# A change to a kernel

A Trainium2 kernel in Tile. Each change is traced through the code before it is run; then its result is given, and at the end why.

## The inputs

From the reference program:

~~~python
D_MODEL = 1024
BATCH = 1
SEQ = 2048
DEPTH = 1
DEC_BATCH = 1
DEC_SEQ = 512
PAST_LEN = 128
HEAD_DIM = 64
A_HEADS = 8
A_WIDTH = A_HEADS * HEAD_DIM
B_HEADS = 4
B_QK_WIDTH = 2 * B_HEADS * HEAD_DIM
B_WIDTH = B_HEADS * 2 * HEAD_DIM
D_MIX = A_WIDTH + B_WIDTH
IN_SPLITS = (A_WIDTH, A_WIDTH, A_WIDTH, A_WIDTH, B_QK_WIDTH, B_QK_WIDTH, B_WIDTH, B_WIDTH)
D_IN_PROJ = A_WIDTH * 4 + B_QK_WIDTH * 2 + B_WIDTH * 2
DILATED_PATTERNS = ((128, 1), (512, 4), (2048, 16))
BAND_BLOCK = 64
DENSE_Q_BLOCK = 128
ROPE_THETA = 500000.0
ROPE_DIM = HEAD_DIM // 4
NORM_EPS = 1e-6
MASK_VALUE = -1e30
kernel_name = "hybrid_dilated_diff_encoder"
_drawn_inputs = setup_inputs
def setup_inputs(seed: int = 0) -> dict:
    key = jax.random.key(seed)
    ks = jax.random.split(key, 16)
    f32 = jnp.float32
    return {
        "x_prompt": jax.random.normal(ks[0], (BATCH, SEQ, D_MODEL), f32),
        "x_sample": jax.random.normal(ks[1], (DEC_BATCH, DEC_SEQ, D_MODEL), f32),
        "c_prompt": jax.random.normal(ks[2], (BATCH, D_MODEL), f32),
        "c_sample": jax.random.normal(ks[3], (DEC_BATCH, D_MODEL), f32),
        "w_in": jax.random.normal(ks[4], (DEPTH, D_MODEL, D_IN_PROJ), f32) * D_MODEL ** -0.5,
        "w_out": jax.random.normal(ks[5], (DEPTH, D_MIX, D_MODEL), f32) * D_MIX ** -0.5,
        "g_pre": 1.0 + 0.02 * jax.random.normal(ks[6], (DEPTH, D_MODEL), f32),
        "g_post": 1.0 + 0.02 * jax.random.normal(ks[7], (DEPTH, D_MODEL), f32),
        "w_ada": jax.random.normal(ks[8], (DEPTH, D_MODEL, 3 * D_MODEL), f32) * (0.5 * D_MODEL ** -0.5),
        "b_ada": 0.01 * jax.random.normal(ks[9], (DEPTH, 3 * D_MODEL), f32),
        "lam_q1": 0.1 * jax.random.normal(ks[10], (DEPTH, HEAD_DIM), f32),
        "lam_k1": 0.1 * jax.random.normal(ks[11], (DEPTH, HEAD_DIM), f32),
        "lam_q2": 0.1 * jax.random.normal(ks[12], (DEPTH, HEAD_DIM), f32),
        "lam_k2": 0.1 * jax.random.normal(ks[13], (DEPTH, HEAD_DIM), f32),
        "g_sub": 1.0 + 0.02 * jax.random.normal(ks[14], (DEPTH, 2 * HEAD_DIM), f32),
    }
def setup_inputs(seed=0):
    import zlib
    import numpy as np
    out = dict(_drawn_inputs(seed))
    spreads = {}
    factors = {'g_pre': 6.734,
     'g_post': 8.0,
     'b_ada': 3.918,
     'lam_q1': 8.0,
     'lam_q2': 3.569,
     'g_sub': 8.0}
    for name, (base, spread) in spreads.items():
        noise = np.random.default_rng([zlib.crc32(name.encode()), seed]).standard_normal(out[name].shape)
        drawn = base * np.exp(spread * noise) if base else spread * noise
        out[name] = __import__('jax').numpy.asarray(drawn.astype(out[name].dtype))
    for name, factor in factors.items():
        out[name] = (out[name] * factor).astype(out[name].dtype)
    return out
~~~

## The kernel

This version passes the check below.

~~~python
import math
from contextlib import ExitStack
import concourse.bass as bass
import concourse.tile as tile
from concourse import mybir
from concourse._compat import with_exitstack
F32 = mybir.dt.float32
F32R = mybir.dt.float32r
F16 = mybir.dt.float16
BF16 = mybir.dt.bfloat16
I32 = mybir.dt.int32
AF = mybir.ActivationFunctionType
ALU = mybir.AluOpType
AX = mybir.AxisListType
PSUM = bass.MemoryType.PSUM
DRAM = bass.MemoryType.DRAM
P = 128
D = 1024
KT = 8
EPS = 1e-6
BIG = 2.0 ** 60
LN2 = math.log(2.0)
OFF = [1, 0, 0]
MCF = [2.5, 2.5]
MCA = [1, 1]
PPB, HLB, WPB, HB = 5, 4, 4, 2
AQ = 1
LEAD = [0, 0, 0, 0]
OPC = [0, 20, 24, 24, 30]
ORDER = (0, 4, 1, 5, 2, 6, 3, 7)
@with_exitstack
def hybrid_kernel(ctx, tc, x_p, x_s, w_in, w_ada, w_out, cvec, cols, lamv, gsub,
                  tab, m23, m1, ident, out_p, out_s):
    nc = tc.nc
    X = {"p": x_p, "s": x_s}
    OUT = {"p": out_p, "s": out_s}
    SQ = {r: X[r].shape[0] for r in "ps"}
    NSB = {r: SQ[r] // 512 for r in "ps"}
    TAB0 = {"p": 0, "s": SQ["p"] // P}
    RI = {"p": 0, "s": 1}
    ROWS = {r: NSB[r] > 1 for r in "ps"}
    SMAX = max(SQ.values())
    NU = len(ORDER)
    NTM = SMAX // P
    const = ctx.enter_context(tc.tile_pool(name="const", bufs=1))
    big = ctx.enter_context(tc.tile_pool(name="big", bufs=1))
    kv = ctx.enter_context(tc.tile_pool(name="kv", bufs=2))
    qp = ctx.enter_context(tc.tile_pool(name="qp", bufs=2))
    ev = ctx.enter_context(tc.tile_pool(name="ev", bufs=2))
    pp = ctx.enter_context(tc.tile_pool(name="pp", bufs=PPB))
    hl = ctx.enter_context(tc.tile_pool(name="hl", bufs=HLB))
    at = ctx.enter_context(tc.tile_pool(name="at", bufs=1))
    tn = ctx.enter_context(tc.tile_pool(name="tn", bufs=6))
    stack_wp = ctx.enter_context(ExitStack())
    wp = stack_wp.enter_context(tc.tile_pool(name="wp", bufs=WPB))
    dr = ctx.enter_context(tc.tile_pool(name="dr", bufs=1, space=DRAM))
    at_buf = at.tile([P, 12288], F16, tag="at", name="at")
    at_n = {3: 0, 2: 0}
    def at_pair(n, *dims):
        i = at_n[n]
        at_n[n] = (i + 1) % n
        w = 12288 // n // 2
        out = []
        for x in range(2):
            t = at_buf[:, (2 * i + x) * w:(2 * i + x) * w + math.prod(dims)]
            names = "abc"[:len(dims)]
            out.append(t.rearrange(f"p ({' '.join(names)}) -> p {' '.join(names)}",
                                   **dict(zip(names[1:], dims[1:]))))
        return out
    PS = {}
    def psum(sw, sc, pj, pv):
        if PS:
            PS["stack"].close()
        st = PS["stack"] = ctx.enter_context(ExitStack())
        PS["w"] = sw
        for tag, n in (("sc", sc), ("pj", pj), ("pv", pv)):
            PS[tag] = st.enter_context(tc.tile_pool(name=f"ps_{tag}{sw}", bufs=n, space=PSUM))
    def PT(shape, tag):
        return T(PS[tag], shape, F32, tag)
    psum(512, 3, 3, 2)
    uid = [0]
    def nm(s):
        uid[0] += 1
        return f"{s}_{uid[0]}"
    RARE = ("p2", "g2", "g3", "G", "E", "S", "mg", "ag")
    def T(pool, shape, dt, tag, **kw):
        if tag in RARE:
            kw = {"bufs": 2}
        return pool.tile(shape, dt, tag=tag, name=nm(tag), **kw)
    def C(shape, dt, name):
        return const.tile(shape, dt, tag=name, name=name)
    mm = nc.tensor.matmul
    act = nc.scalar.activation
    V = nc.vector
    def smul(out, in_, s):
        V.tensor_scalar_mul(out, in_, s)
    id_sb = C([P, P], F32, "id_sb")
    nc.sync.dma_start(id_sb, ident)
    cc = C([P, KT, 2], F32, "cc")
    nc.sync.dma_start(cc, cvec)
    cols_sb = C([P, 42], F32, "cols")
    nc.sync.dma_start(cols_sb, cols)
    tab_sb = C([P, tab.shape[1], 32], F32, "tab_sb")
    nc.sync.dma_start(tab_sb, tab)
    gsub_sb = C([P, 1], F32, "gsub_sb")
    nc.sync.dma_start(gsub_sb, gsub)
    lam_sb = T(hl, [P, 4, 64], F32, "hl")
    nc.sync.dma_start(lam_sb, lamv.partition_broadcast(P))
    EPS_T = EPS
    mhalf = C([P, 1], F32, "mhalf")
    nc.gpsimd.memset(mhalf, -0.5)
    h_dram = {(r, c): dr.tile([P, 2, KT, 512], F16, tag=f"h{r}{c}", name=f"h{r}{c}")
              for r in "ps" for c in range(NSB[r])}
    y_dram = {r: [dr.tile([P, KT, 512], F32, tag=f"y{r}{c}", name=f"y{r}{c}") for c in range(NSB[r])]
              for r in "ps"}
    gg_dram = dr.tile([KT, 2, P], F32, tag="gg", name="gg")
    vb = {r: [dr.tile([4, SQ[r] // 4 + 32, 256], F16, tag=f"vb{r}{i}", name=f"vb{r}{i}") for i in range(2)]
          for r in "ps"}
    lt = T(pp, [P, 64], F32, "pp")
    ld = C([P, 2], F32, "ld")
    for i in range(2):
        V.tensor_tensor_reduce(lt, lam_sb[:, 2 * i, :], lam_sb[:, 2 * i + 1, :], 1.0, 0.0,
                               ALU.mult, ALU.add, ld[:, i:i + 1])
    le = C([P, 2], F32, "le")
    act(le, ld, AF.Exp)
    lam = C([P, 1], F32, "lam")
    V.scalar_tensor_tensor(lam, le[:, 0:1], 0.8 - 0.6, le[:, 1:2], op0=ALU.add, op1=ALU.subtract)
    nlam = C([P, 1], F32, "nlam")
    smul(nlam, lam, -1.0)
    lp1 = C([P, 1], F32, "lp1")
    V.scalar_tensor_tensor(lp1, lam, 0.0, nlam, op0=ALU.add, op1=ALU.max)
    V.tensor_scalar_add(lp1, lp1, 1.0)
    sigc = C([P, 1], F32, "sigc")
    V.reciprocal(sigc, lp1)
    smul(sigc, sigc, 2.0 ** 13)
    def pow2(e_out, inv_out, src, name):
        g = T(tn, [P, 1], F32, "p2")
        V.tensor_scalar_max(g, src, 1e-30)
        V.tensor_scalar(e_out.bitcast(I32), g.bitcast(I32), 0x7F800000, None, op0=ALU.bitwise_and)
        V.tensor_scalar(inv_out.bitcast(I32), e_out.bitcast(I32), 0x7F800000, None, op0=ALU.bitwise_xor)
    one_sb = C([1, P], F32, "one_sb")
    nc.gpsimd.memset(one_sb, 1.0)
    def allmax(col, tag="pv"):
        tp = PT([P, 512], tag)
        nc.tensor.transpose(tp[0:1, 0:P], col, id_sb)
        m = T(tn, [1, 1], F32, "am1")
        V.reduce_max(m, tp[0:1, 0:P], axis=AX.X)
        bc = PT([P, 512], tag)
        mm(bc[:, 0:1], lhsT=one_sb, rhs=m, start=True, stop=True)
        return bc[:, 0:1]
    RAW = {}
    def raw_load(n):
        raw = T(big, [P, KT, 512], F32, "raw", bufs=1)
        nc.sync.dma_start(raw, w_in[ORDER[n]])
        RAW[n] = raw
    th = C([P, KT, 2], F32, "cth")
    act(th, cc, AF.Tanh, scale=0.5)
    smul(cc, cc, 0.5)
    V.scalar_tensor_tensor(cc, th, 1.0, cc, op0=ALU.add, op1=ALU.mult)
    def silu_c():
        scp = T(ev, [P, KT, 32], F32, "tk")
        nc.gpsimd.memset(scp, 0.0)
        nc.gpsimd.tensor_copy(scp[:, :, 0:2], cc)
        return scp
    def ada(ps, wa, scp, b0):
        pr = PT([P, 512], "pj")
        for half in range(2):
            for t in range(4):
                mm(pr[32 * t:32 * t + 32, :], lhsT=scp[:, 4 * half + t, :], rhs=wa[4 * half + t],
                   start=half == 0, stop=half == 1)
        md = T(hl, [P, 512], F32, "hl")
        act(md, pr, AF.Copy)
        for q in range(4):
            mm(ps[:, b0 + q, :], lhsT=md[:, q * P:(q + 1) * P], rhs=cols_sb[:, 40:42], start=True, stop=True)
    mod = C([P, 16, 2], F32, "mod")
    gs, sh, ish = {}, {}, {}
    def modulation():
        ps = PT([P, 16, 2], "pv")
        scp = silu_c()
        was = []
        for n in range(4):
            if n < 2:
                t = T(big, [P, KT, 512], F32, "h", bufs=HB)
                halves = t[:, 0:4], t[:, 4:8]
            elif n == 2:
                halves = [T(kv, [P, KT // 2, 512], F32, "K") for _ in range(2)]
            else:
                halves = [T(wp, [P, KT // 2, 512], F32, "w") for _ in range(2)]
            for h, wh in enumerate(halves):
                nc.sync.dma_start(wh, w_ada[n][:, 4 * h:4 * h + 4])
            was.append([wh[:, k, :] for wh in halves for k in range(4)])
        yield
        for n, wa in enumerate(was):
            ada(ps, wa, scp, 4 * n)
        yield
        V.tensor_tensor(mod, ps, cols_sb[:, 0:16, None].to_broadcast([P, 16, 2]), op=ALU.add)
        for r in "ps":
            i = RI[r]
            gs[r] = C([P, KT], F32, f"gs{r}")
            sh[r] = C([P, KT], F32, f"sh{r}")
            ish[r] = C([P, 1], F32, f"ish{r}")
            V.scalar_tensor_tensor(gs[r], mod[:, 8:16, i], 1.0, cols_sb[:, 24:32], op0=ALU.add, op1=ALU.mult)
            g2 = T(tn, [P, 2], F32, "g2")
            V.tensor_reduce(g2[:, 0:1], gs[r], axis=AX.X, op=ALU.max, apply_absolute_value=True)
            V.tensor_reduce(g2[:, 1:2], mod[:, 0:8, i], axis=AX.X, op=ALU.max, apply_absolute_value=True)
            G = T(tn, [P, 1], F32, "G")
            V.tensor_add(G, g2[:, 0:1], g2[:, 1:2])
            E = T(tn, [P, 1], F32, "E")
            S = T(tn, [P, 1], F32, "S")
            pow2(E, S, allmax(G, "pj"), f"h{r}")
            smul(ish[r], E, 2.0 ** -8)
            smul(S, S, 2.0 ** 7)
            smul(sh[r], mod[:, 0:8, i], S)
            smul(gs[r], gs[r], S)
    gcol = C([P, KT, 2], F32, "gcol")
    def gate_half(n):
        wa = T(big, [P, KT, 512], F32, "raw", bufs=1)
        nc.sync.dma_start(wa, w_ada[4 + n])
        yield 0.0
        ps = PT([P, 4, 2], "pv")
        ada(ps, [wa[:, k, :] for k in range(KT)], silu_c(), 0)
        yield 2.5
        f = slice(4 * n, 4 * n + 4)
        V.tensor_tensor(gcol[:, f], ps, cols_sb[:, 16 + 4 * n:20 + 4 * n, None].to_broadcast([P, 4, 2]), op=ALU.add)
        V.tensor_tensor(gcol[:, f], gcol[:, f], cols_sb[:, 32 + 4 * n:36 + 4 * n, None].to_broadcast([P, 4, 2]),
                        op=ALU.mult)
        yield 0.0
        if n == 1:
            gT = PT([16, P], "pv")
            nc.tensor.transpose(gT, gcol.rearrange("p k r -> p (k r)"), id_sb)
            gs16 = T(ev, [16, P], F32, "o")
            act(gs16, gT, AF.Copy)
            nc.sync.dma_start(gg_dram.rearrange("k r i -> (k r) i"), gs16)
        yield 0.0
    isw = C([P, 8], F32, "isw")
    W = {}
    WS = {}
    def raw_scale(n):
        g, raw = ORDER[n], RAW[n]
        mg = T(tn, [P, 8], F32, "mg")
        for q in range(KT):
            V.tensor_reduce(mg[:, q:q + 1], raw[:, q, :], axis=AX.X, op=ALU.max, apply_absolute_value=True)
            yield 0.0
        ag = T(tn, [P, 1], F32, "ag")
        V.reduce_max(ag, mg, axis=AX.X)
        E = T(tn, [P, 1], F32, "E")
        S = C([P, 1], F32, f"wS{g}")
        pow2(E, S, allmax(ag), f"w{g}")
        smul(isw[:, g:g + 1], E, 2.0 ** -13)
        smul(S, S, 2.0 ** 12)
        WS[n] = S
        yield 0.0
    def raw_split(n, i):
        g, raw, S = ORDER[n], RAW[n], WS[n]
        w = T(wp, [P, KT, 2, 256], F16, "w")
        W[g, ("wqg", "wkv")[i]] = w
        for q in range(4):
            src = raw[:, 2 * q:2 * q + 2, 256 * i:256 * i + 256]
            dst = w[:, 2 * q:2 * q + 2]
            act(dst[:, :, 0, :], src, AF.Copy, scale=S)
            V.scalar_tensor_tensor(dst[:, :, 1, :], src, S, dst[:, :, 0, :], op0=ALU.mult, op1=ALU.subtract)
            yield 0.0
    U = {}
    def unit_scalars(r, g):
        u = {}
        s = T(tn, [P, 8], F32, "us", bufs=3)
        iS = s[:, 0:1]
        V.tensor_mul(iS, ish[r], isw[:, g:g + 1])
        u["nsc"] = s[:, 1:2]
        V.tensor_scalar(s[:, 1:2], iS, iS, -(2.0 ** 35), op0=ALU.mult, op1=ALU.mult)
        V.tensor_scalar_min(s[:, 1:2], s[:, 1:2], -(2.0 ** -60))
        u["sc"] = s[:, 2:3]
        smul(s[:, 2:3], s[:, 1:2], -1.0)
        u["hg"] = s[:, 3:4]
        smul(s[:, 3:4], iS, 0.5)
        if g >= 4:
            kap = s[:, 4:5]
            V.tensor_scalar(kap, lp1, iS, 2.0 ** 5, op0=ALU.mult, op1=ALU.mult)
            u["k2"] = s[:, 5:6]
            V.tensor_scalar(s[:, 5:6], kap, kap, 1.0 / 128, op0=ALU.mult, op1=ALU.mult)
            u["kb"] = s[:, 6:7]
            V.tensor_scalar(s[:, 6:7], kap, s[:, 3:4], 1.0 - (0.8 - 0.6), op0=ALU.mult, op1=ALU.mult)
        else:
            u["ca"] = s[:, 4:5]
            V.tensor_scalar(s[:, 4:5], iS, s[:, 3:4], 2.0 ** 4, op0=ALU.mult, op1=ALU.mult)
            rs = s[:, 5:6]
            V.reciprocal(rs, s[:, 2:3])
            smul(s[:, 1:2], s[:, 1:2], 2.0 * LN2)
            m0, m9 = (0, 992) if r == "p" else (480 - 32 * (SQ[r] // P - 1), 480 + SQ[r] // 4)
            mk = T(qp, [P, m9 - m0 + 768], BF16, "mask" + r, bufs=1)
            for src, dst in ((m23[:, m0:m9], mk[:, 0:m9 - m0]), (m1.rearrange("p a b -> p (a b)"), mk[:, m9 - m0:])):
                t = T(pp, [P, 1024], F32, "pp")[:, 0:src.shape[1]]
                nc.sync.dma_start(t, src)
                V.tensor_scalar(dst, t, rs, 0.5, op0=ALU.mult, op1=ALU.mult)
            u["m23"], u["m0"] = mk[:, 0:m9 - m0], m0
            u["m1"] = mk[:, m9 - m0:].rearrange("p (a b) -> p a b", a=3)
        U[r, g].update(u)
    HT = {}
    def rsqrt_mean(ss, scale):
        v = T(tn, [P, 1], F32, "rv")
        V.tensor_scalar(v, ss, scale, EPS, op0=ALU.mult, op1=ALU.add)
        o = T(tn, [P, 1], F32, "ro")
        nc.gpsimd.tensor_tensor(o, v, mhalf, op=ALU.pow)
        return o
    def spill_h(r, c):
        nc.sync.dma_start(h_dram[r, c], HT[r, c])
    def load_h(r, c):
        hT = T(big, [P, 2, KT, 512], F16, "h", bufs=HB)
        for q in range(4):
            nc.sync.dma_start(hT[:, q // 2, 4 * (q % 2):4 * (q % 2) + 4, :],
                              h_dram[r, c][:, q // 2, 4 * (q % 2):4 * (q % 2) + 4, :])
        HT[r, c] = hT
    def norm_x(r, c):
        xv = X[r].rearrange("(c p j) d -> c p j d", p=P, j=4)
        xs = []
        for j in range(4):
            xt = T(pp, [P, D], F32, "pp")
            nc.sync.dma_start(xt, xv[c, :, j, :])
            ss = T(tn, [P, 1], F32, "ss")
            jk = T(hl, [P, D], BF16, "hl")
            act(jk, xt, AF.Square, accum_out=ss)
            smul(xt, xt, rsqrt_mean(ss, 1.0 / D))
            xs.append(xt)
            yield 0.05
        XN[r, c] = xs
    XN = {}
    def make_h(r, c):
        yield from norm_x(r, c)
        xs = XN[r, c]
        hT = T(big, [P, 2, KT, 512], F16, "h", bufs=HB)
        HT[r, c] = hT
        for k in range(KT):
            tp = PT([P, 4, P], "sc")
            for j in range(4):
                nc.tensor.transpose(tp[:, j, :], xs[j][:, k * P:(k + 1) * P], id_sb)
            yield 0.7
            h32 = T(hl, [P, 512], F32, "hl")
            act(h32, tp, AF.Identity, scale=gs[r][:, k:k + 1], bias=sh[r][:, k:k + 1])
            V.tensor_copy(hT[:, 0, k, :], h32)
            V.tensor_sub(hT[:, 1, k, :], h32, hT[:, 0, k, :])
            yield 0.05
        spill_h(r, c)
    def first_h(r):
        for _ in norm_x(r, 0):
            pass
        xs = XN[r, 0]
        xT = [T(kv, [P, 4, 512], F32, "V") for _ in range(2)]
        for j in range(4):
            for h in range(2):
                tp = PT([P, 4, P], "sc")
                for k in range(4):
                    nc.tensor.transpose(tp[:, k, :], xs[j][:, (4 * h + k) * P:(4 * h + k + 1) * P], id_sb)
                act(xT[h][:, :, j * P:(j + 1) * P], tp, AF.Copy)
        yield
        hT = T(big, [P, 2, KT, 512], F16, "h", bufs=HB)
        HT[r, 0] = hT
        for k in range(KT):
            xk = xT[k // 4][:, k % 4, :]
            act(hT[:, 0, k, :], xk, AF.Identity, scale=gs[r][:, k:k + 1], bias=sh[r][:, k:k + 1])
            V.tensor_scalar(xk, xk, gs[r][:, k:k + 1], sh[r][:, k:k + 1], op0=ALU.mult, op1=ALU.add)
            V.tensor_sub(hT[:, 1, k, :], xk, hT[:, 0, k, :])
        spill_h(r, 0)
        yield
    TERMS = ((0, 0), (0, 1), (1, 0))
    def rope(q32, t0):
        x = q32[:, :, :, 0:16]
        cs = tab_sb[:, t0:t0 + 2, None, 0:16].to_broadcast([P, 2, 2, 16])
        sn = tab_sb[:, t0:t0 + 2, None, 16:24].to_broadcast([P, 2, 2, 8])
        sp = tab_sb[:, t0:t0 + 2, None, 24:32].to_broadcast([P, 2, 2, 8])
        t1 = T(ev, [P, 2, 2, 16], F32, "rp1")
        t2 = T(ev, [P, 2, 2, 16], F32, "rp2")
        nc.gpsimd.tensor_mul(t1, x, cs)
        nc.gpsimd.tensor_mul(t2[:, :, :, 0:8], x[:, :, :, 8:16], sn)
        nc.gpsimd.tensor_mul(t2[:, :, :, 8:16], x[:, :, :, 0:8], sp)
        nc.gpsimd.tensor_add(x, t1, t2)
    def kv_proj(r, g, c):
        w = W[g, "wkv"]
        u = U[r, g]
        hT = HT[r, c]
        isB = g >= 4
        for pr in range(2):
            ps = PT([P, 2, 256], "pj")
            for jj in range(2):
                j = 2 * pr + jj
                for k in range(KT):
                    for i, (a, b) in enumerate(TERMS):
                        mm(ps[:, jj, :], lhsT=hT[:, a, k, j * P:(j + 1) * P], rhs=w[:, k, b, :],
                           start=(k == 0 and i == 0), stop=(k == KT - 1 and i == 2))
                    if k % 2:
                        yield 0.66
            t0 = 4 * c + 2 * pr
            k32 = T(ev, [P, 2, 2, 64], F32, "q32")
            act(k32.rearrange("p a b d -> p a (b d)"), ps[:, :, 0:128], AF.Copy, scale=2.0 ** -19)
            Vt = u["V"][:, t0:t0 + 2, :]
            if isB:
                vh, vl = Vt[:, :, 0:128], Vt[:, :, 128:256]
                pv = ps[:, :, 128:256]
            else:
                v4 = Vt.rearrange("p t (m a b) -> p (t m) a b", m=2, b=64)
                vh, vl = v4[:, :, 0, :], v4[:, :, 1, :]
                pv = ps[:, :, 128:256].rearrange("p t (m b) -> p t m b", b=64)
            act(vh, pv, AF.Copy, scale=2.0 ** -18)
            V.scalar_tensor_tensor(vl, pv, 2.0 ** -18, vh, op0=ALU.mult, op1=ALU.subtract)
            rope(k32, TAB0[r] + t0)
            tk = T(ev, [P, 512], F16, "tk")
            if isB:
                t4 = tk.rearrange("p (t m s d) -> p t m s d", t=2, m=2, s=2)
                x = c % 2 if ROWS[r] else 0
                act(t4[:, :, :, x, :], k32, AF.Copy)
                V.tensor_sub(t4[:, :, :, 1 - x, :], k32, t4[:, :, :, x, :])
                nc.sync.dma_start_transpose(
                    out=u["K"][:, t0:t0 + 2, :, :].rearrange("p t m k -> p (t m) k"), in_=tk)
            else:
                t4 = tk.rearrange("p (m t s d) -> p t m s d", t=2, m=2, s=2)
                act(t4[:, :, :, 0, :], k32, AF.Copy)
                V.tensor_sub(t4[:, :, :, 1, :], k32, t4[:, :, :, 0, :])
                for m in range(2):
                    nc.sync.dma_start_transpose(
                        out=u["K"][:, m, 2 * pr:2 * pr + 2, 16 + P * c:16 + P * (c + 1)],
                        in_=tk[:, 256 * m:256 * m + 256])
                nc.sync.dma_start(
                    u["vb"][2 * pr:2 * pr + 2, 16 + P * c:16 + P * (c + 1), :].rearrange("t p d -> p t d"), Vt)
            yield 0.05
    def new_unit(r, g):
        S = SQ[r]
        Cc = S // 4
        u = U[r, g] = {}
        x = "" if r == "p" else r
        kt = T(kv, [P, 2 * S + 256], F16, "K" + x, bufs=2)
        if g >= 4:
            u["K"] = kt[:, :2 * S].rearrange("p (t m k) -> p t m k", m=2, k=P)
        else:
            u["K"] = kt.rearrange("p (m j i) -> p m j i", m=2, j=4)
            nc.gpsimd.memset(u["K"][:, :, :, 0:16], 0.0)
            nc.gpsimd.memset(u["K"][:, :, :, 16 + Cc:32 + Cc], 0.0)
            u["vb"] = vb[r][g % 2]
        u["V"] = T(kv, [P, S // P, 256], F16, "V" + x, bufs=2)
    def load_v1(r, g, c):
        v1 = T(kv, [P, 5, 256], F16, "V1", bufs=2)
        u = U[r, g]
        for j in range(4):
            nc.sync.dma_start(
                v1[32 * j:32 * j + 32, :, :],
                u["vb"][j, 128 * c:128 * c + 160, :].rearrange("(w u) d -> u w d", u=32))
        u["V1", c] = v1
    def qg_proj(r, g, c):
        w = W[g, "wqg"]
        u = U[r, g]
        hT = HT[r, c]
        Qc = T(qp, [P, 4, 2, 2, P], F16, "Qc", bufs=2)
        for pr in range(2):
            ps = PT([P, 2, 256], "pj")
            for jj in range(2):
                j = 2 * pr + jj
                for k in range(KT):
                    for i, (a, b) in enumerate(TERMS):
                        mm(ps[:, jj, 0:128], lhsT=hT[:, a, k, j * P:(j + 1) * P], rhs=w[:, k, b, 0:128],
                           start=(k == 0 and i == 0), stop=(k == KT - 1 and i == 2))
                    if k % 4 == 3:
                        yield 0.7
            t0 = 4 * c + 2 * pr
            q32 = T(ev, [P, 2, 2, 64], F32, "q32")
            act(q32.rearrange("p a b d -> p a (b d)"), ps[:, :, 0:128], AF.Copy,
                scale=2.0 ** -19 * (1.0 if g >= 4 else 0.5 / LN2))
            rope(q32, TAB0[r] + t0)
            tq = T(ev, [P, 4, 4, 64], F16, "tq")
            qv = q32.rearrange("p t m d -> p (t m) d")
            hs, l0, l1 = (slice(0, 2), 2, 3) if g >= 4 and ROWS[r] else (slice(0, 4, 3), 1, 2)
            act(tq[:, :, hs, :], qv[:, :, None, :].to_broadcast([P, 4, 2, 64]), AF.Copy)
            V.tensor_sub(tq[:, :, l0, :], qv, tq[:, :, 0, :])
            V.tensor_copy(tq[:, :, l1, :], tq[:, :, l0, :])
            nc.sync.dma_start_transpose(
                out=Qc[:, 2 * pr:2 * pr + 2].rearrange("p t m s k -> p (t m s) k"),
                in_=tq.rearrange("p a b d -> p (a b d)"))
            yield 0.05
        ps = PT([P, 512], "pj")
        for k in range(KT):
            for i, (a, b) in enumerate(TERMS):
                mm(ps, lhsT=w[:, k, b, 128:256], rhs=hT[:, a, k, :],
                   start=(k == 0 and i == 0), stop=(k == KT - 1 and i == 2))
            yield 0.65
        th = T(qp, [P, 512], F32, "sg", bufs=3)
        act(th, ps, AF.Tanh, scale=u["hg"])
        V.scalar_tensor_tensor(th, th, 1.0, ps, op0=ALU.add, op1=ALU.mult)
        u["Q", c], u["sg", c] = Qc, th
        yield 0.05
    yam = C([P, sum(NSB.values()), 8], F32, "yam")
    y_made = {}
    def y_out(r, g, c, y):
        V.tensor_reduce(yam[:, c + (r == "s") * NSB["p"], g:g + 1], y, axis=AX.X, op=ALU.max,
                        apply_absolute_value=True)
        nc.sync.dma_start(y_dram[r][c][:, g, :], y)
        y_made[r, c] = y_made.get((r, c), 0) + 1
    class ItemB:
        def __init__(self, r, g, c, j, st):
            self.a = r, g, c, j, st
        def front(self):
            r, g, c, j, st = self.a
            u = U[r, g]
            S = SQ[r]
            HW = min(1024, S)
            NH = S // HW
            K = u["K"]
            Qc = u["Q", c]
            Z = T(tn, [P, 4], F32, "Z")
            pt = {}
            for m in range(2):
                nb = T(tn, [P, 2], F32, "nb")
                pss = []
                for hf in range(NH):
                    ps = PT([P, PS["w"]], "sc")
                    pss.append(ps)
                    for n in range(HW // 512):
                        t = hf * 8 + n * 4
                        mm(ps[:, n * 512:(n + 1) * 512], lhsT=Qc[:, j, m, 0, :], rhs=K[:, t:t + 4, m, :],
                           start=True, stop=False)
                    for n in range(HW // 512):
                        t = hf * 8 + n * 4
                        x = slice(64 * n, 64 * n + 64) if ROWS[r] else slice(0, P)
                        mm(ps[:, n * 512:(n + 1) * 512], lhsT=Qc[x, j, m, 1, :], rhs=K[x, t:t + 4, m, :],
                           start=False, stop=True)
                    V.tensor_scalar(ps[:, :HW], ps[:, :HW], u["nsc"], nb[:, 0:1] if hf else 3e38,
                                    op0=ALU.mult, op1=ALU.min, accum_out=nb[:, hf:hf + 1])
                    yield 0.43 * (HW // 512)
                if m == 0:
                    yield "mid"
                for hf in range(NH):
                    pt[m, hf] = T(pp, [P, 1024], F32, "pp")
                    act(pt[m, hf][:, :HW], pss[hf][:, :HW], AF.Exp, scale=-1.0, bias=nb[:, NH - 1:NH],
                        accum_out=Z[:, 2 * m + hf:2 * m + hf + 1])
            yield "late"
            rz = T(tn, [P, 4], F32, "rz")
            if NH == 2:
                zs = T(tn, [P, 2], F32, "zs")
                V.tensor_add(zs, Z[:, 0::2], Z[:, 1::2])
            else:
                zs = Z[:, 0::2]
            V.reciprocal(rz[:, 0:2], zs)
            V.tensor_scalar(rz[:, 2:3], zs[:, 0:1], rz[:, 1:2], nlam, op0=ALU.mult, op1=ALU.mult)
            nc.gpsimd.tensor_tensor(rz[:, 3:4], rz[:, 0:1], sigc, op=ALU.mult)
            self.ah, self.al = at_pair(3, S // P, P)
            self.lo = []
            for hf in range(NH):
                a = pt[1, hf][:, :HW]
                V.scalar_tensor_tensor(a, a, rz[:, 2:3], pt[0, hf][:, :HW], op0=ALU.mult, op1=ALU.add)
                hi = T(hl, [P, 1024], F16, "hl")
                act(hi[:, :HW], a, AF.Copy, scale=rz[:, 3:4])
                nc.sync.dma_start_transpose(out=self.ah[:, hf * 8:hf * 8 + HW // P, :], in_=hi[:, :HW])
                self.lo.append((a, hi[:, :HW], rz[:, 3:4]))
        def tail1(self):
            HW = min(1024, SQ[self.a[0]])
            for hf, (a, hi, sg) in enumerate(self.lo):
                lo = T(hl, [P, 1024], F16, "hl")
                V.scalar_tensor_tensor(lo[:, :HW], a, sg, hi, op0=ALU.mult, op1=ALU.subtract)
                nc.sync.dma_start_transpose(out=self.al[:, hf * 8:hf * 8 + HW // P, :], in_=lo[:, :HW])
            yield 0.0
        def tail2(self):
            r, g, c, j, st = self.a
            u = U[r, g]
            NT = SQ[r] // P
            Vv = u["V"]
            po = PT([P, 512], "pv")
            for i, (a, b) in enumerate(((self.ah, 0), (self.ah, 1), (self.al, 0))):
                for k in range(NT):
                    mm(po[:, :128], lhsT=a[:, k, :], rhs=Vv[:, k, 128 * b:128 * b + 128],
                       start=(k == 0 and i == 0), stop=(k == NT - 1 and i == 2))
                    if k % 4 == 3:
                        yield 0.23
            self.o = T(ev, [P, P], F32, "o")
            jk = T(ev, [P, P], BF16, "ojk", bufs=1)
            ss = T(tn, [P, 1], F32, "ss")
            act(jk, po[:, :128], AF.Square, accum_out=ss)
            act(self.o, po[:, :128], AF.Copy)
            v = T(tn, [P, 1], F32, "rv")
            nc.gpsimd.tensor_scalar(v, ss, u["k2"], EPS_T, op0=ALU.mult, op1=ALU.add)
            self.rst = T(tn, [P, 1], F32, "ro")
            nc.gpsimd.tensor_tensor(self.rst, v, mhalf, op=ALU.pow)
            nc.gpsimd.tensor_tensor(self.rst, self.rst, u["kb"], op=ALU.mult)
            yield 0.05
        def tail3(self):
            r, g, c, j, st = self.a
            u = U[r, g]
            act(self.o, self.o, AF.Copy, scale=self.rst)
            pt_ = PT([P, 512], "pv")
            nc.tensor.transpose(pt_[:, :128], self.o, id_sb)
            yield 0.1
            if "yt" not in st:
                st["yt"] = T(qp, [P, 4, P], F32, "yt")
            V.scalar_tensor_tensor(st["yt"][:, j, :], pt_[:, :128], gsub_sb, u["sg", c][:, j * P:(j + 1) * P],
                                   op0=ALU.mult, op1=ALU.mult)
            if j == 3:
                y_out(r, g, c, st["yt"].rearrange("p a b -> p (a b)"))
    def krange(r, c):
        k0, k1 = max(0, c - 2), min(SQ[r] // 512, c + 3)
        return k0, k1 - k0
    class ItemA:
        def __init__(self, r, g, c, h, bb, st):
            self.a = r, g, c, h, bb, st
        def front(self):
            r, g, c, h, bb, st = self.a
            u = U[r, g]
            S = SQ[r]
            k0, nk = krange(r, c)
            Cc = P * nk
            NA = Cc + 256
            o = 0 if NA <= 512 else 512 - Cc
            m1 = slice(o + Cc, o + NA)
            NB = S // P
            b = 4 * c + bb
            K = u["K"]
            Qc = u["Q", c]
            ps = PT([P, PS["w"]], "sc")
            for s in range(2):
                for j in range(4):
                    mm(ps[32 * j:32 * j + 32, o:o + Cc], lhsT=Qc[:, j, h, s, 32 * bb:32 * bb + 32],
                       rhs=K[:, h, j, 16 + P * k0:16 + P * k0 + Cc], start=s == 0, stop=s == 1)
            yield 0.53 * Cc / 512
            kw = K[:, h, :, 32 * b:32 * b + 64].rearrange("p j (w u) -> p w j u", w=2)
            for s in range(2):
                for j in range(4):
                    mm(ps[32 * j:32 * j + 32, m1], lhsT=Qc[:, j, h, s, 32 * bb:32 * bb + 32], rhs=kw,
                       start=s == 0, stop=s == 1)
            yield 0.22
            sb = self.sb = T(pp, [P, 1024], F32, "pp")
            nb = T(tn, [P, 2], F32, "nb")
            mo = 480 - 32 * b + P * k0 - u["m0"]
            V.tensor_tensor_reduce(sb[:, :Cc], ps[:, o:o + Cc], u["m23"][:, mo:mo + Cc],
                                   u["nsc"], 3e38, ALU.add, ALU.min, nb[:, 0:1])
            V.tensor_tensor_reduce(sb[:, Cc:NA], ps[:, m1],
                                   u["m1"][:, 0 if b == 0 else 2 if b == NB - 1 else 1, :],
                                   u["nsc"], nb[:, 0:1], ALU.add, ALU.min, nb[:, 1:2])
            yield "mid"
            self.Z = Z = T(tn, [P, 4], F32, "Z")
            act(sb[:, :NA], sb[:, :NA], AF.Exp, scale=-1.0, bias=nb[:, 1:2], accum_out=Z[:, 0:1])
            yield "late"
        def tail1(self):
            r, g, c, h, bb, st = self.a
            Cc = P * krange(r, c)[1]
            NA = Cc + 256
            sb, Z = self.sb, self.Z
            if ("ah", h) not in st:
                st["ah", h], st["al", h] = at_pair(2, 4, Cc // P + 2, P)
            smul(Z[:, 1:2], Z[:, 0:1], 2.0 ** -14)
            rz = Z[:, 2:3]
            V.reciprocal(rz, Z[:, 1:2])
            hi = T(hl, [P, 1024], F16, "hl")
            act(hi[:, :NA], sb[:, :NA], AF.Copy, scale=rz)
            lo = T(hl, [P, 1024], F16, "hl")
            V.scalar_tensor_tensor(lo[:, :NA], sb[:, :NA], rz, hi[:, :NA], op0=ALU.mult, op1=ALU.subtract)
            nc.sync.dma_start_transpose(out=st["ah", h][:, bb], in_=hi[:, :NA])
            nc.sync.dma_start_transpose(out=st["al", h][:, bb], in_=lo[:, :NA])
            yield 0.0
        def tail2(self):
            r, g, c, h, bb, st = self.a
            if bb != 3:
                return
            u = U[r, g]
            k0, NKC = krange(r, c)
            Vv, V1 = u["V"], u["V1", c]
            ah, al = st["ah", h], st["al", h]
            po = PT([P, 512], "pv")
            pj = po.rearrange("p (j b i) -> p j b i", j=4, b=4)
            for j in range(4):
                for kc in range(NKC):
                    for i, a in enumerate((ah, al)):
                        mm(pj[:, j], lhsT=Vv[:, 4 * (k0 + kc) + j, 128 * h:128 * h + 128],
                           rhs=a[:, :, kc, 32 * j:32 * j + 32], start=(j == 0 and kc == 0 and i == 0), stop=False)
                yield 0.11 * NKC
            for bb in range(4):
                for w in range(2):
                    for i, a in enumerate((ah, al)):
                        mm(pj[:, :, bb, :], lhsT=V1[:, bb + w, 128 * h:128 * h + 128],
                           rhs=a[:, bb, NKC + w, :], start=False, stop=(bb == 3 and w == 1 and i == 1))
            yield 0.9
            m = slice(64 * h, 64 * h + 64)
            x = slice(64 - 64 * h, 128 - 64 * h)
            if h == 0:
                st["tsb"] = T(qp, [P, 512], F32, "yt")
            tsb = st["tsb"]
            act(tsb[m, :], po[x, :], AF.Copy, scale=u["ca"][x])
            V.scalar_tensor_tensor(tsb[m, :], po[m, :], u["ca"][m], tsb[m, :], op0=ALU.mult, op1=ALU.add)
        def tail3(self):
            r, g, c, h, bb, st = self.a
            if h == 1 and bb == 3:
                u = U[r, g]
                V.tensor_mul(st["tsb"], st["tsb"], u["sg", c])
                y_out(r, g, c, st["tsb"])
            yield 0.0
    def items(r, g, c):
        st = {}
        if g >= 4:
            return [ItemB(r, g, c, j, st) for j in range(4)]
        return [ItemA(r, g, c, h, bb, st) for h in range(2) for bb in range(4)]
    PIPE = []
    def run_items(its):
        for it in its:
            p1 = PIPE[-1] if PIPE else None
            p2 = PIPE[-2] if len(PIPE) > 1 else None
            front = it.front() if it else iter(("mid", "late"))
            for x in front:
                if x == "mid":
                    if p2:
                        yield from p2.tail2()
                    if isinstance(p2, ItemA):
                        yield from p2.tail3()
                    if p1:
                        yield from p1.tail1()
                elif x == "late":
                    if isinstance(p2, ItemB):
                        yield from p2.tail3()
                else:
                    yield x
            PIPE.append(it)
    WO = {}
    wo = {}
    def wo_scale():
        mg = T(tn, [P, 8], F32, "mg")
        for q in range(4):
            raw = T(wp, [P, 2, D], F32, "w")
            nc.sync.dma_start(raw, w_out[:, 2 * q:2 * q + 2, :])
            for i in range(2):
                V.tensor_reduce(mg[:, 2 * q + i:2 * q + i + 1], raw[:, i, :], axis=AX.X, op=ALU.max,
                                apply_absolute_value=True)
                yield 0.0
        ag = T(tn, [P, 1], F32, "ag")
        V.reduce_max(ag, mg, axis=AX.X)
        E = T(tn, [P, 1], F32, "E")
        wo["S"] = C([P, 1], F32, "woS")
        wo["i"] = C([P, 1], F32, "woi")
        pow2(E, wo["S"], allmax(ag), "wo")
        smul(wo["i"], E, 2.0 ** -13 * 2.0 ** -13)
        smul(wo["S"], wo["S"], 2.0 ** 12)
        yield 0.0
    def load_wo(n):
        if n == 0:
            t = T(big, [P, KT, 2, 512], F16, "raw", bufs=1)
            hi, lo = t[:, :, 0, :], t[:, :, 1, :]
        else:
            hi, lo = [T(kv, [P, KT, 512], F16, tag) for tag in "KV"]
        for q in range(2):
            raw = T(wp, [P, 4, 512], F32, "w")
            nc.sync.dma_start(raw, w_out[:, 4 * q:4 * q + 4, 512 * n:512 * n + 512])
            for k in range(4):
                act(hi[:, 4 * q + k, :], raw[:, k, :], AF.Copy, scale=wo["S"])
                V.scalar_tensor_tensor(lo[:, 4 * q + k, :], raw[:, k, :], wo["S"], hi[:, 4 * q + k, :],
                                       op0=ALU.mult, op1=ALU.subtract)
                yield 0.0
        WO[n] = [(hi[:, k, :], lo[:, k, :]) for k in range(KT)]
    GG = {}
    def load_gg():
        gt = T(wp, [P, 2, D], F32, "w")
        for r in "ps":
            GG[r] = gt[:, RI[r], :]
            nc.sync.dma_start(GG[r].rearrange("p (k i) -> p k i", k=KT),
                              gg_dram[:, RI[r], :].partition_broadcast(P))
    xv = {r: X[r].rearrange("(c p j) d -> c p j d", p=P, j=4) for r in "ps"}
    ov = {r: OUT[r].rearrange("(c p j) d -> c p j d", p=P, j=4) for r in "ps"}
    YS = {}
    def y_scale(r, c):
        ag = T(tn, [P, 1], F32, "ag")
        V.reduce_max(ag, yam[:, c + (r == "s") * NSB["p"], :], axis=AX.X)
        s = T(tn, [P, 4], F32, "ys")
        pow2(s[:, 0:1], s[:, 1:2], allmax(ag), "y")
        V.tensor_scalar(s[:, 0:1], s[:, 0:1], wo["i"], None, op0=ALU.mult)
        smul(s[:, 1:2], s[:, 1:2], 2.0 ** 12)
        V.tensor_scalar(s[:, 2:3], s[:, 0:1], s[:, 0:1], 1.0 / D, op0=ALU.mult, op1=ALU.mult)
        YS[r, c] = s
    def y_first(r, c, j):
        if j == 0:
            y_scale(r, c)
        s = YS[r, c]
        t = T(wp, [P, 8 * D], mybir.dt.uint8, "w")
        y32 = t[:, 0:4 * D].bitcast(F32)
        yh, yl = t[:, 4 * D:6 * D].bitcast(F16), t[:, 6 * D:8 * D].bitcast(F16)
        nc.sync.dma_start(y32.rearrange("p (k i) -> p k i", k=KT), y_dram[r][c][:, :, P * j:P * j + P])
        act(yh, y32, AF.Copy, scale=s[:, 1:2])
        V.scalar_tensor_tensor(yl, y32, s[:, 1:2], yh, op0=ALU.mult, op1=ALU.subtract)
        return yh.rearrange("p (k i) -> p k i", k=KT), yl.rearrange("p (k i) -> p k i", k=KT)
    def out_proj(tiles):
        nxt = None
        for n, (r, c, j) in enumerate(tiles):
            while nxt is None:
                if y_made[r, c] == NU:
                    nxt = y_first(r, c, j)
                else:
                    yield 0.65
            yh, yl = nxt
            nxt = None
            s = YS[r, c]
            if PS["w"] == 512:
                xt, jk = T(pp, [P, D], F32, "pp"), T(pp, [P, D], F32, "pp")
            else:
                t = T(wp, [P, 2, D], F32, "w")
                xt, jk = t[:, 0, :], t[:, 1, :]
            nc.sync.dma_start(xt, xv[r][c, :, j, :])
            ss = T(tn, [P, 2], F32, "ss2")
            for h in range(2):
                ps = PT([P, 512], "pj")
                for k in range(KT):
                    wh, wl = WO[h][k]
                    for i, (a, b) in enumerate(((yh, wh), (yh, wl), (yl, wh))):
                        mm(ps, lhsT=a[:, k, :], rhs=b,
                           start=(k == 0 and i == 0), stop=(k == KT - 1 and i == 2))
                    yield 0.65
                    if nxt is None and n + 1 < len(tiles) and y_made[tiles[n + 1][:2]] == NU:
                        nxt = y_first(*tiles[n + 1])
                sq = T(hl, [P, 512], F32, "hl")
                act(sq, ps, AF.Square, accum_out=ss[:, h:h + 1])
                V.tensor_mul(jk[:, 512 * h:512 * h + 512], ps, GG[r][:, 512 * h:512 * h + 512])
            v = T(tn, [P, 1], F32, "rv")
            V.tensor_add(v, ss[:, 0:1], ss[:, 1:2])
            V.tensor_scalar(v, v, s[:, 2:3], EPS, op0=ALU.mult, op1=ALU.add)
            o = T(tn, [P, 1], F32, "ro")
            nc.gpsimd.tensor_tensor(o, v, mhalf, op=ALU.pow)
            nc.gpsimd.tensor_tensor(o, o, s[:, 0:1], op=ALU.mult)
            V.scalar_tensor_tensor(jk, jk, o, xt, op0=ALU.mult, op1=ALU.add)
            nc.sync.dma_start(ov[r][c, :, j, :], jk)
            yield 0.1
    def run(gen):
        for _ in gen:
            pass
    def chain(*gens):
        for g in gens:
            yield from g
    def call(f, *a):
        f(*a)
        yield 0.0
    def weave(a, b, off=OFF[1]):
        for x in a:
            yield x
            with tc.high_priority(offset=off):
                x = next(b, 0.0)
            yield x
        while True:
            with tc.high_priority(offset=off):
                x = next(b, None)
            if x is None:
                return
            yield x
    def interleave(main, mcost, fill, fcost, lead=0):
        m = f = 0.0
        done = False
        while True:
            with tc.high_priority(offset=OFF[0]):
                cst = next(main, None)
            if cst is None:
                break
            m += cst
            while not done and f / fcost < (m - lead) / mcost:
                try:
                    f += next(fill)
                except StopIteration:
                    done = True
        if not done:
            run(fill)
    assert NSB["s"] == 1
    SBS = [("p", c) for c in range(NSB["p"])] + [("s", 0)]
    NS = len(SBS)
    outp = out_proj([(r, c, j) for r, c in SBS for j in range(4)])
    def upto(gen, cost):
        while cost > 0:
            x = next(gen, None)
            if x is None:
                return
            cost -= x
            yield x
    g0 = ORDER[0]
    h0 = first_h("p")
    next(h0)
    md = modulation()
    next(md)
    raw_load(0)
    run(raw_scale(0))
    run(md)
    for i in (1, 0):
        run(raw_split(0, i))
    next(h0)
    for r in "ps":
        new_unit(r, g0)
        unit_scalars(r, g0)
    zt = T(ev, [16, 4, 256], F16, "tq")
    nc.gpsimd.memset(zt, 0.0)
    for r in "ps":
        for i in range(2):
            Cc = SQ[r] // 4
            nc.sync.dma_start(vb[r][i][:, 0:16, :].rearrange("j p d -> p j d"), zt)
            nc.sync.dma_start(vb[r][i][:, 16 + Cc:32 + Cc, :].rearrange("j p d -> p j d"), zt)
    raw_load(1)
    prev = ("p", 0)
    for n, (r, c) in enumerate(SBS):
        work = [kv_proj(r, g0, c)]
        if n == 0:
            work.append(qg_proj(r, g0, c))
        if n == 2:
            work.append(raw_scale(1))
        if n == 3:
            work += [raw_split(1, 1), raw_split(1, 0)]
        if n + 1 < NS:
            interleave(make_h(*SBS[n + 1]), 6.4, chain(*work), 11 * len(work))
        else:
            run(chain(*work))
    if g0 < 4:
        load_v1("p", g0, 0)
    load_h(*SBS[1])
    psum(1024, 3, 1, 1)
    for n, g in enumerate(ORDER):
        g2 = ORDER[n + 1] if n + 1 < NU else None
        for i, (r, c) in enumerate(SBS):
            fl, fc = [], 0.01
            side = iter(())
            if n + 1 < NU or i + 2 < NS:
                load_h(*SBS[(i + 2) % NS])
            if i == 0 and n + 2 < NU:
                raw_load(n + 2)
            if n + 2 < NU:
                if i == 1:
                    side = raw_scale(n + 2)
                elif i == 2:
                    side = raw_split(n + 2, 1)
                elif i == 4:
                    side = raw_split(n + 2, 0)
            elif n + 2 == NU:
                if i < 2:
                    side = gate_half(i)
                elif i == 2:
                    side = wo_scale()
                elif i == 3:
                    side = load_wo(0)
            elif i == 0:
                side = chain(load_wo(1), call(load_gg))
            if i == 0:
                at_n[3] = 0
            if i == 0 and g2 is not None:
                for x in "ps":
                    new_unit(x, g2)
            r2, c2 = SBS[(i + 1) % NS]
            if i + 1 < NS:
                fl.append(qg_proj(r2, g, c2))
                fc += 11
                if g < 4:
                    fl.append(call(load_v1, r2, g, c2))
            if g2 is not None:
                fl.append(kv_proj(r2, g2, c2))
                fc += 11
                if i + 1 == NS:
                    for x in "ps":
                        fl.insert(0, call(unit_scalars, x, g2))
                    fl.append(qg_proj(r2, g2, c2))
                    fc += 11
                    if g2 < 4:
                        fl.append(call(load_v1, r2, g2, c2))
            if g2 is None and i >= 1:
                fl.append(upto(outp, OPC[i]))
                fc += OPC[i]
            main = run_items(items(r, g, c) + ([None, None] if n + 1 == NU and i + 1 == NS else []))
            if g >= 4:
                mc = MCF[r == "p"] * 4 * (1.55 * SQ[r] / 512 + 0.15)
            else:
                mc = MCA[r == "p"] * 8 * (0.53 * SQ[r] / 2048 + 0.22) + 2 * (0.11 * SQ[r] / 128 + 0.9)
            interleave(main, mc, weave(chain(*fl), side), fc, LEAD[2 * (r == "p") + (g < 4)])
    for x in outp:
        if x == 0.1:
            break
    psum(512, 1, 5, 2)
    run(outp)
_ARGS = ("x_p", "x_s", "w_in", "w_ada", "w_out", "cvec", "cols", "lamv", "gsub",
         "tab", "m23", "m1", "ident")
def _tables(sizes):
    import numpy as np
    half = 8
    f32 = np.float32
    inv = np.power(f32(500000.0), -np.arange(half, dtype=f32) / f32(half)).astype(f32)
    tabs = []
    for S in sizes:
        pos = np.arange(S).astype(f32)
        ang = pos[:, None] * inv[None, :]
        cos, sin = np.cos(ang).astype(f32), np.sin(ang).astype(f32)
        t = np.concatenate([cos, cos, -sin, sin], axis=1)
        tabs.append(t.reshape(S // 512, 128, 4, 32).transpose(1, 0, 2, 3).reshape(128, S // 128, 32))
    tab = np.concatenate(tabs, axis=1)
    p = np.arange(128)
    i = (p % 32)[:, None]
    j = (p // 32)[:, None]
    d = np.arange(992)[None, :] - 480 - i
    cnt = (np.abs(d) <= 64).astype(int) + ((d % 4 == 0) & (np.abs(d) <= 256)).astype(int)
    m23 = np.where(cnt == 2, 1.0, np.where(cnt == 1, 0.0, -BIG)).astype(f32)
    q = np.arange(256)[None, :]
    w, jk, u = q // 128, (q // 32) % 4, q % 32
    rel = 4 * (32 * w - 16 + u - i) + jk - j
    ok = np.abs(rel) <= 64
    first = ok & ~((w == 0) & (u < 16))
    lastm = ok & ~((w == 1) & (u >= 16))
    m1 = np.stack([np.where(m, 0.0, -BIG) for m in (first, ok, lastm)], axis=1).astype(f32)
    return dict(tab=tab, m23=m23, m1=m1, ident=np.eye(128, dtype=f32))
def _layout(inputs):
    import numpy as np
    a = {k: np.asarray(v) for k, v in inputs.items()}
    o = {}
    o["x_p"], o["x_s"] = a["x_prompt"][0], a["x_sample"][0]
    w = a["w_in"][0]
    blocks = []
    for g in range(8):
        base, i = (0, g) if g < 4 else (2048, g - 4)
        q, k, v, gt = (w[:, base + 512 * n + 128 * i: base + 512 * n + 128 * i + 128] for n in range(4))
        blocks.append(np.concatenate([q, gt, k, v], axis=1))
    o["w_in"] = np.stack(blocks).reshape(8, 8, 128, 512).transpose(0, 2, 1, 3)
    o["w_ada"] = a["w_ada"][0].reshape(8, 128, 6, 512).transpose(2, 1, 0, 3)
    o["w_out"] = a["w_out"][0].reshape(8, 128, 1024).transpose(1, 0, 2)
    c = np.stack([a["c_prompt"][0], a["c_sample"][0]], axis=-1)
    o["cvec"] = c.reshape(8, 128, 2).transpose(1, 0, 2)
    o["cols"] = np.concatenate([a["b_ada"][0], a["g_pre"][0], a["g_post"][0]]).reshape(40, 128).T
    sel = np.tile(np.eye(32, 2, dtype=np.float32), (4, 1))
    o["cols"] = np.concatenate([o["cols"], sel], axis=1)
    o["lamv"] = np.concatenate([a["lam_q1"], a["lam_k1"], a["lam_q2"], a["lam_k2"]])
    o["gsub"] = a["g_sub"][0].reshape(128, 1)
    o.update(_tables((o["x_p"].shape[0], o["x_s"].shape[0])))
    return {k: np.ascontiguousarray(o[k]) for k in _ARGS}
def kernel(**inputs):
    import concourse.bacc as _bacc
    import concourse.tile as _tile
    from concourse.bass_utils import run_bass_kernel_spmd as _run
    nc = _bacc.Bacc("TRN2", target_bir_lowering=False, num_devices=1, dynamic_dma_scratch_size=1024)
    arrays, args = {}, []
    lay = _layout(inputs)
    for name in _ARGS:
        arr = lay[name]
        arrays[f"in_{name}_dram"] = arr
        args.append(nc.dram_tensor(f"in_{name}_dram", arr.shape, mybir.dt.from_np(arr.dtype),
                                   kind="ExternalInput").ap())
    for i, name in enumerate(("x_p", "x_s")):
        args.append(nc.dram_tensor(f"out_{i}_dram", lay[name].shape, F32, kind="ExternalOutput").ap())
    with _tile.TileContext(nc, schedule_with_timeline_sim=True) as tc:
        hybrid_kernel(tc, *args)
    r = _run(nc, [arrays], core_ids=[0])
    return (r.results[0]["out_0_dram"][None], r.results[0]["out_1_dram"][None])
~~~

## The check

Each version is built for the chip and then run in the instruction-level simulator with its race detector on. The run must end, and the outputs must be finite and agree with the reference within bounds. A version can fail by a data race, a semaphore race, a deadlock, NaN or inf, wrong values, a read of memory that it has not written, or a refusal by the build. The simulator fills memory that was never written with NaN and refuses most reads of bytes that still belong to an earlier tile. Tile gives a tile its slot at its first write; tiles of one tag take their slots in the order in which the code first writes them, while other ready work may be reordered; a deadlock over slots is found when the kernel is built.

## Change 1, to the kernel above

~~~diff
--- before.py
+++ after.py
@@ -27,7 +27,7 @@
 AQ = 1
 LEAD = [0, 0, 0, 0]
 OPC = [0, 20, 24, 24, 30]
-ORDER = (0, 4, 1, 5, 2, 6, 3, 7)
+ORDER = (4, 0, 5, 1, 6, 2, 7, 3)
 @with_exitstack
 def hybrid_kernel(ctx, tc, x_p, x_s, w_in, w_ada, w_out, cvec, cols, lamv, gsub,
                   tab, m23, m1, ident, out_p, out_s):
@@ -228,7 +228,7 @@
         if n == 1:
             gT = PT([16, P], "pv")
             nc.tensor.transpose(gT, gcol.rearrange("p k r -> p (k r)"), id_sb)
-            gs16 = T(ev, [16, P], F32, "o")
+            gs16 = T(hl, [16, P], F32, "hl")
             act(gs16, gT, AF.Copy)
             nc.sync.dma_start(gg_dram.rearrange("k r i -> (k r) i"), gs16)
         yield 0.0
@@ -787,11 +787,7 @@
             yh, yl = nxt
             nxt = None
             s = YS[r, c]
-            if PS["w"] == 512:
-                xt, jk = T(pp, [P, D], F32, "pp"), T(pp, [P, D], F32, "pp")
-            else:
-                t = T(wp, [P, 2, D], F32, "w")
-                xt, jk = t[:, 0, :], t[:, 1, :]
+            xt, jk = T(pp, [P, D], F32, "pp"), T(pp, [P, D], F32, "pp")
             nc.sync.dma_start(xt, xv[r][c, :, j, :])
             ss = T(tn, [P, 2], F32, "ss2")
             for h in range(2):
@@ -904,6 +900,8 @@
     load_h(*SBS[1])
     psum(1024, 3, 1, 1)
     for n, g in enumerate(ORDER):
+        if n + 1 == NU and g < 4:
+            psum(1024, 2, 3, 1)
         g2 = ORDER[n + 1] if n + 1 < NU else None
         for i, (r, c) in enumerate(SBS):
             fl, fc = [], 0.01
~~~

### Trace

1. The diff in order.
- `ORDER` becomes (4,0,5,1,6,2,7,3): B units at even n, A units at odd n. It touches weights, K/V, `vb`, masks, `at_buf`, and which unit is last.
- `gs16` ([16,128] F32, 512 B) moves from `ev` tag "o" to `hl` tag "hl".
- `xt, jk` in `out_proj` always come from `pp` (5 slots of 4 KiB), no longer from `wp` while the PSUM width is 1024.
- `psum(1024, 2, 3, 1)` runs before n=7, since g=3<4.

2. Start with g0=4. `new_unit` skips the memsets, and `K` is `kt[:, :2*S]`. For "p", kv_proj writes tiles t0=0,2,..,14 over c=0..3, so 16 tiles of 2x128 are filled before any ItemB reads. For "s", t0=0 and 2 fill 4 tiles. `unit_scalars` at g=4 sets `k2`, `kb`, `hg`, `nsc`, all of which come before qg_proj and the items read them.

3. Is anything of an A unit missing now that g0 is B? Unit 0 gets K and V from `new_unit` at n=0, i=0. Its weights come from `raw_split(1, ..)` in the first loop, where ORDER[1]=0. Its mask and scalars come from `call(unit_scalars, x, g2)` at i=4, and its V1 for chunk 0 from `load_v1` at i=4. The skipped `load_v1("p", g0, 0)` is not needed. The pads of `vb` are still written by the `zt` DMAs before the first loop. `vb[r][g % 2]` still alternates 0,1,0,1 over A units.

4. `at_buf`. B to A: 20 B items end on indices 0 and 1 of three pairs. At A item 1's "mid", `p2.tail2()` of the last B item is traced before `p1.tail1()` writes a pair. A to B: the last A item reads pair 1 (columns 6144 up) in tail2 at B item 1's mid, while B item 1 writes 4096..8192 after "late". B item 0 writes 0..4096, which is disjoint from the live pair. An A unit makes 10 pair calls, so its index returns to 0. All reads are of the intended data.

5. `gs16`. At n=6 the unit is B, holding two `hi` tiles in `hl` until the next item's tail1 makes two `lo`. Could `md` and `gs16` fill the four slots and block `lo`, which reads `hi`? `md` is freed by four small matmuls and `gs16` by one DMA, and neither needs a `lo`; slots come from a free pool. The cycle does not close. The write is a ScalarE copy of 16 partitions from PSUM to SBUF, and 512 B fits the slot.

6. gate_half under a B unit also takes "pv" (one buffer) and yields before its VectorE read. A following `po` waits for that read, which depends only on `ps` and `cols_sb`. In the other direction `po` is freed by `act(jk..)` and `act(self.o..)`, which need nothing from the gate. `pr` in "pj" waits for a projection tile whose readers are equally independent.

7. The PSUM switch. 2x2 + 3 + 1 = 8 banks, exactly the bank count the Trainium skill gives for PSUM. Is a tile of the old pools still needed? `interleave` exhausts main and fill before n=7; PIPE keeps two ItemB objects holding only `pt`, `hi`, `ah`. Their `po` and `pt_` are taken after the switch through `PS["pv"]`. `outp` has not started, as its first step is at n=7, i=1. Pool names repeat only after closing, as `ps_sc512` also does.

8. Last unit A. `[None, None]`: the first None runs tail2 and tail3 of item L-1 and tail1 of L; the second has p1=None, which is guarded, and runs tail2 and tail3 of L. Thus `y_out` for ("s",0) occurs, and every `y_made` reaches 8. For ("p",0) this comes at item 2 of chunk 1; out_proj yields 0.65 until then. ItemA scores at c=1 need 768 columns of 1024, with the m1 part starting at 512, on a bank edge.

9. `pp` at n=7. ItemA holds `sb` from its front to the next item's tail1, so about two live; `xt` and `jk` add two. 4 of 5. Does an out_proj tile wait on an ItemA that waits on `pp`? Its `y_first` is already traced, and after it WO, GG, the small `tn` tiles and "pj"/"hl" slots matter, all likely freed in time. WO[1] and GG are complete when i=0 drains its side. `wp` now has less load: W[3,"wqg"], GG and up to two `y_first` tiles make four.

10. At n=6, live weights are W[7,"wqg"] and both of unit 3, leaving one slot for wo_scale's raws, each freed after two reduces. load_wo(0) also cycles through it. load_wo(1) takes K and V slots once unit 7's last tails for "p" finish, which PIPE traces in the ("s",0) chunk of n=6.

11. Nothing found fails. The riskiest access is `xt`/`jk` sharing `pp` with ItemA's `sb`; it closes on tail1's last read `V.scalar_tensor_tensor(lo[:, :NA], sb[:, :NA], ...)`, which reads nothing from out_proj. The forecast is a pass, with a small residue for a slot deadlock.

Verdict before the run: it passes the check (chance of passing: 88 in 100).

### Result

The version passed the check. It also gave the right result on a Trainium2 chip.

## Why change 1 passed

A near version deadlocked:

~~~text
DeadlockException: Deadlock detected!
Tile us_3796_25360 (needed by I-25361, InstTensorTensor from kernel.py::268) is waiting for a slot of tag 'us' of pool 'tn' (bufs=3); all of that tag's slots are held by us_3211_21644, us_3213_21656, us_3792_25344.
Tile pv_3465_23308 (needed by I-23309, InstMatmult from kernel.py::230) is waiting for a slot of tag 'pv' of pool 'ps_pv1024' (bufs=1); all of that tag's slots are held by pv_3464_23291.
Tile hl_3591_24104 (needed by I-24105, InstActivation from kernel.py::547) is waiting for a slot of tag 'hl' of pool 'hl' (bufs=4); all of that tag's slots are held by hl_3560_23926, hl_3561_23930, hl_3578_24049, hl_3579_24052.
[cut]
~~~

From that version to this one:

~~~diff
--- before.py
+++ after.py
@@ -229,5 +229,5 @@
             gT = PT([16, P], "pv")
             nc.tensor.transpose(gT, gcol.rearrange("p k r -> p (k r)"), id_sb)
-            gs16 = T(ev, [16, P], F32, "o")
+            gs16 = T(hl, [16, P], F32, "hl")
             act(gs16, gT, AF.Copy)
             nc.sync.dma_start(gg_dram.rearrange("k r i -> (k r) i"), gs16)
~~~

Hunk 1 puts unit 7, a B unit, at n=6, where `gate_half(1)` runs as side work of chunk 1. ItemB's tail2 holds the single `pv` slot in `po` and yields between its matmuls. The gate can then be traced there: `gT` wants `pv`, and its copy writes `gs16`. Only afterwards does the code write `self.o`.

With `gs16` in `ev` tag "o", a cycle closes. `po` is freed by `act(self.o, po[:, :128], AF.Copy)`. `self.o` must follow `gs16`, because tiles of one tag are first written in code order. `gs16` needs `gT`, and `gT` needs `po`'s slot. The near run shows `pv_3465_23308` waiting for a matmult while `pv_3464_23291` holds the only slot. The message places that matmult at kernel.py::230, which by the hunk header of the diff above is `nc.tensor.transpose(gT, ...)`, so the waiting tile is `gT`. The holder was named just before it. It must be `po`, since apart from the waiting `gT` itself `po` is the only "pv" tile whose release waits for a tile of tag "o". The `us` and `hl` waits are likely consequences.

`gs16 = T(hl, [16, P], F32, "hl")` removes the order edge. `po` needs `ah` and `al`, whose `hi` and `lo` were traced earlier, and `V`; its readers need `jk` in "ojk", `ss` and `self.o`, none of which now waits for the gate. The item behind it holds two `hi` of the four `hl` slots, so `gs16` finds room. The old order ran unit 3, an A unit, at n=6, and ItemA never uses tag "o". The ordering rule is stated with the check; the lines come from the code.

The trace in hindsight. The forecast was right. Step 6 decided it: `po` is freed by reads that "need nothing from the gate". That holds only because `gs16` left tag "o". Step 5 tested the new tag for room but never asked what the old one did beside ItemB, and step 11 named `xt`/`jk` as riskiest, so the trace reached the real risk only in part.

Step 7, "holding only `pt`, `hi`, `ah`", is false: both items also hold `self.al`, and the last but one has already written it in tail1. Step 8, "item 2 of chunk 1", is item 1 in the zero-based count of step 4.

The pass settles the slot doubts of steps 9 and 10 and the bank switch of step 7 for this build.

To carry over. When a reorder makes side work run beside a different kind of unit, check each tag the two share: a side tile written first in code order must not wait on a PSUM slot that only the unit's later tile of that tag can free.
